# A change to a kernel

A Trainium2 kernel in raw Bass. Each change is traced through the code before it is run; then its result is given, and at the end why.

## The inputs

From the reference program:

~~~python
D_MODEL = 1024
BATCH = 1
SEQ = 256
DEPTH = 2
HEAD_DIM = 64
ROPE_THETA = 10000.0
RMS_EPS = 1e-6
QBLK = 128
NEG_INF = -1e30
GRID_W = 64
NA_HEADS = 8
NA_ROWS = 8
NA_COLS = 16
NA_WIDTH = NA_HEADS * HEAD_DIM
MLA_HEADS = 8
MLA_Q_RANK = 256
MLA_KV_RANK = 128
MLA_NOPE = 64
MLA_ROPE = 32
MLA_V = 64
DIL_PAIRS = ((128, 1), (512, 4), (2048, 16))
DIL_GROUPS = len(DIL_PAIRS)
DIL_HEADS = D_MODEL // HEAD_DIM
D_FF = 4 * D_MODEL
N_EVEN = (DEPTH + 1) // 2
N_ODD = DEPTH // 2
EVEN_IN = 3 * NA_WIDTH + MLA_Q_RANK + MLA_KV_RANK + MLA_ROPE
EVEN_MIX = NA_WIDTH + MLA_HEADS * MLA_V
ODD_IN = DIL_GROUPS * 3 * DIL_HEADS * HEAD_DIM
ODD_MIX = DIL_HEADS * HEAD_DIM
N_A = DEPTH // 2
N_B = DEPTH - N_A
MEM_LEN = 256
MEM_HEADS = 4
MEM_HEAD_DIM = D_MODEL // 8
MEM_WIDTH = MEM_HEADS * MEM_HEAD_DIM
CONV_DIM = D_MODEL
CONV_WIDTH = 3
FOX_HEADS = 8
FOX_HEAD_DIM = D_MODEL // FOX_HEADS
FOX_WIDTH = FOX_HEADS * FOX_HEAD_DIM
D_FF_2 = ((8 * D_MODEL // 3 + 255) // 256) * 256
def setup_inputs(seed=0):
    out = dict(first_inputs(seed))
    for name, value in second_inputs(seed + 1).items():
        if name != "x":
            out[name + "_2"] = value
    return out
def setup_inputs(seed=0):
    import zlib
    import numpy as np
    out = dict(_drawn_inputs(seed))
    spreads = {}
    factors = {'ev_q_norm': 3.533,
     'ffn_norm_2': 3.611,
     'mem_norm_2': 8.0,
     'kv_norm_2': 8.0,
     'final_norm_2': 2.714}
    for name, (base, spread) in spreads.items():
        noise = np.random.default_rng([zlib.crc32(name.encode()), seed]).standard_normal(out[name].shape)
        drawn = base * np.exp(spread * noise) if base else spread * noise
        out[name] = __import__('jax').numpy.asarray(drawn.astype(out[name].dtype))
    for name, factor in factors.items():
        out[name] = (out[name] * factor).astype(out[name].dtype)
    return out
~~~

## The kernel

This version passes the check below. Parts that the changes do not touch are left out, as marked.

~~~python
from contextlib import ExitStack
import numpy as np
import concourse.bass as bass
from concourse import mybir
F32 = mybir.dt.float32
F32R = mybir.dt.float32r
ALU = mybir.AluOpType
ACT = mybir.ActivationFunctionType
AXIS = mybir.AxisListType
P = 128
S = 256
TT = S // P
D = 1024
KD = D // P
CH = 2048
TCOLS = CH // KD
# ... lines 17 to 21 left out
ROWS, GRID = 4, 64
SLOTS = 6
# ... lines 24 to 31 left out
GAINS = {}
# ... lines 33 to 37 left out
    GAINS[_name] = _at
# ... lines 39 to 42 left out
        self.sem, self.n, self.dyn = sem, 0, 0
# ... lines 44 to 48 left out
def repeat(engine, n, body, counts=(), straight=False):
# ... lines 50 to 61 left out
class Plan:
    def __init__(self):
        self.stages, self.g, self.u, self.down = [], 0, 0, 0
    def add(self, kind, name, chunks=0, uses=0, **more):
        st = dict(kind=kind, name=name, g=self.g, u=self.u, n=chunks, down=self.down, **more)
        self.g += chunks
        self.u += uses
        self.down += kind == "down"
        self.stages.append(st)
# ... lines 71 to 78 stand in the diff
        p.add("natural", name, 2 * blocks, blocks, w=weight, col=col, blocks=blocks,
              ncols=ncols, **more)
    def down(name, weight, rows, scale=1.0, ncols=D, ks=2, after="x", src="h", **more):
# ... lines 82 to 93 stand in the diff
    norm("mlp0")
    up("mlp_up", w["mlp_w1"][0], 0, FF1 // TCOLS, post="relu2", dest="h")
    down("mlp_down", w["mlp_w2"][0], FF1)
    norm("mix1")
# ... lines 98 to 136 stand in the diff
    w = {
# ... lines 138 to 152 left out
    with ctx:
        def sb(name, shape, dt=F32):
            return ctx.enter_context(nc.sbuf_tensor(name, shape, dt))
        def sem(name):
            return ctx.enter_context(nc.semaphore(name))
# ... lines 158 to 175 stand in the diff
        def region(at, n):
            return U[:, at:at + n]
        H0 = 0
# ... lines 179 to 197 stand in the diff
        consts_in = sem("consts_in")
        gain_in = sem("gain_in")
        x_in, mem_in = sem("x_in"), sem("mem_in")
        raw_full = [sem("raw_full0"), sem("raw_full1")]
        w_hi = sem("w_hi")
        w_lo = sem("w_lo")
        chunk_done = sem("chunk_done")
        tile_done = sem("tile_done")
        acc_read = sem("acc_read")
        cross_out = sem("cross_out")
        h_done = sem("h_done")
        st_hi, st_lo = sem("st_hi"), sem("st_lo")
        x_new = sem("x_new")
        n_sq = sem("n_sq")
        n_rstd = sem("n_rstd")
        n_scaled = sem("n_scaled")
        n_tr = sem("n_tr")
        n_hi = sem("n_hi")
        n_lo = sem("n_lo")
        silu_out = sem("silu_out")
# ... lines 218 to 229 left out
        def head(what, h):
# ... lines 231 to 252 left out
            if what == "fox":
                q = region(RB["fox_q"] + h * S, S)
                k = region(RB["fox_k"] + h * S, S)
                v = lambda g, kt: region(RB["fox_v"] + (h // 4) * 1024 + kt * 512 + (h % 4) * P, P)
# ... lines 257 to 263 stand in the diff
            return dict(G=1, q=[q], k=[k], v=v, y=y, pb=0, scale=P ** -0.5, bias=None, R=RB, h=h)
# ... lines 265 to 267 left out
        for st in stages:
# ... lines 269 to 277 left out
            elif st["kind"] == "up" and st["dest"] == "h":
# ... lines 279 to 287 stand in the diff
                st["i"] = n_norm
# ... lines 289 to 292 left out
        for st in stages:
# ... lines 294 to 298 left out
        for n, e in enumerate(heads):
# ... lines 300 to 315 left out
            e["ptile"] = [region(e["R"]["pt"] + g * 512 if e["G"] == 3
                                 else e["R"]["pt"] + (n % 2) * 512, 512) for g in range(e["G"])]
# ... lines 318 to 330 stand in the diff
                n_glu += st["n"] // 2
# ... lines 332 to 367 left out
        def _(sp):
            sp.dma_start(X[:], a["x"][0].rearrange("(t p) n -> p t n", p=P)).then_inc(x_in, 16)
            def load(g, slot, src, ks, n):
                if not isinstance(g, int) or g >= 2:
                    sp.wait_ge(w_lo, 2 * (g - 1))
                dst = W_raw[:, slot, 0:ks * n].rearrange("p (k n) -> p k n", k=ks)
                sp.dma_start(dst, src).then_inc(raw_full[slot], 16)
            for st in stages:
                g0, n, kind = st["g"], st["n"], st["kind"]
# ... lines 377 to 387 stand in the diff
                            load(g0 + 2 * i + s, slots[s],
                                 w_[:, :, bass.ds(s * FF2 + i * TCOLS, TCOLS)], KD, TCOLS)
# ... lines 390 to 397 left out
                    def body(i):
                        for c in range(2):
                            load(g0 + 2 * i + c, slots[c],
                                 w_[:, 4 * c:4 * c + 4, bass.ds(i * 512, 512)], 4, 512)
# ... lines 402 to 412 left out
                    def body(i):
                        for s in range(2):
                            load(g0 + 2 * i + s, slots[s],
                                 w_[:, bass.ds((2 * i + s) * ks, ks), :], ks, st["ncols"])
# ... lines 417 to 424 left out
        def _(pe):
            mm, tr = nc.tensor.matmul, nc.tensor.transpose
            def chunk_ready(g):
                pe.wait_ge(w_lo, 2 * g + 2)
            def acc_free(u):
                if not isinstance(u, int) or u >= 2:
# ... lines 431 to 451 stand in the diff
                last.then_inc(chunk_done, 1)
            def three(bank, xh, xl, wh, wl, start, stop):
                mm(bank, xh, wh, start=start, stop=False)
                mm(bank, xh, wl, start=False, stop=False)
                return mm(bank, xl, wh, start=False, stop=stop)
            def natural_chunk(g, slot, pair, c, ncols):
                chunk_ready(g)
                for t in range(TT):
                    for ks in range(4):
                        k, n = 4 * c + ks, slice(ks * ncols, (ks + 1) * ncols)
                        if t == 0 and k % 2 == 0:
                            pe.wait_ge(n_lo, xn_ready + k // 2 + 1)
                        last = three(PS[:, 2 * pair + t, 0:ncols],
# ... lines 465 to 470 stand in the diff
                ncols, ks_n = st["ncols"], st["ks"]
                for t in range(TT):
                    for ks in range(ks_n):
                        x = slice(ks * S + t * P, ks * S + (t + 1) * P)
                        for b in range(2):
                            lo, hi = b * 512, min(ncols, b * 512 + 512)
                            n = slice(ks * ncols + lo, ks * ncols + hi)
                            last = three(PS[:, 4 + 2 * t + b, 0:hi - lo],
                                         SX[:, slot, 0, x], SX[:, slot, 1, x],
                                         W_hi[:, slot, n], W_lo[:, slot, n],
                                         first and ks == 0, final and ks == ks_n - 1)
# ... lines 482 to 487 stand in the diff
                g0, u0, n, kind = st["g"], st["u"], st["n"], st["kind"]
                slots, pairs = (g0 % 2, (g0 + 1) % 2), (u0 % 2, (u0 + 1) % 2)
                if kind == "forget":
# ... lines 491 to 512 stand in the diff
                        for c in range(2):
                            natural_chunk(g0 + 2 * b + c, slots[c], (u0 + b) % 2, c, st["ncols"])
                elif kind == "dilated_in":
                    def turn(i, b, q):
# ... lines 517 to 528 left out
                    def body(i):
                        for b in range(6):
                            acc_free(u0 + 6 * i + b)
                            for c in range(2):
                                natural_chunk(g0 + 12 * i + 2 * b + c, slots[c], (u0 + b) % 2, c, 512)
                            if 1 <= b <= 4:
                                turn(i, b - 1, b - 1)
# ... lines 536 to 558 left out
                elif kind == "down":
# ... lines 560 to 566 left out
                    def body(i):
                        for s in range(2):
                            down_chunk(st, g0 + 1 + 2 * i + s, staged + 2 + 2 * i + s,
                                       (g0 + 1 + s) % 2, False, False)
                    repeat(pe, mid // 2, body)
# ... lines 572 to 588 stand in the diff
                                at = (h % 2) * S + t * P
# ... lines 590 to 643 left out
        def _(act):
# ... lines 645 to 652 left out
            def ahead(g, slot):
                if not isinstance(g, int) or g + 1 < G_TOTAL:
                    split_hi(g + 1, 1 - slot)
            def cross(g, u, pair):
                act.wait_ge(chunk_done, g + 1)
                if not isinstance(u, int) or u >= 2:
# ... lines 659 to 664 stand in the diff
                elif st["each"]:
# ... lines 666 to 670 left out
                act.wait_ge(chunk_done, g - 1)
                A(SX[:, slot, 0, 0:st["ks"] * S], down_src(st, j), ACT.Copy).then_inc(st_hi, 1)
            act.dma_start(K[:, 0:P], a["const"][:, 0:P]).then_inc(first_in, 16)
            act.dma_start(G[:], a["gains"]).then_inc(first_in, 16)
            split_hi(0, 0)
            act.wait_ge(first_in, 32)
# ... lines 677 to 713 stand in the diff
                            ahead(g0 + 2 * i + s, slots[s])
# ... lines 715 to 721 stand in the diff
                elif kind == "dilated_in":
                    def keep(i, b):
                        act.wait_ge(rope_tr, 4 * i + b + 1)
                        at = i * DIL_SIZE + (DIL0 + (b // 2) * 2048 + (b % 2) * 1024)
# ... lines 726 to 728 left out
                    def body(i):
                        for b in range(6):
                            for c in range(2):
                                ahead(g0 + 12 * i + 2 * b + c, slots[c])
                            if b >= 2:
                                keep(i, b - 2)
                    repeat(act, DIL_G, body)
                elif kind == "down":
                    def body(i):
                        for s in range(2):
                            stage_hi(st, 2 * i + s, g0 + 2 * i + s, slots[s])
                            ahead(g0 + 2 * i + s, slots[s])
# ... lines 741 to 788 left out
        def _(dve):
# ... lines 790 to 794 left out
            def split_lo(g, slot):
                for h in range(2):
                    dve.wait_ge(w_hi, 2 * g + h + 1)
                    V.tensor_tensor(W_lo[:, slot, halves(slot, h)], W_raw[:, slot, halves(slot, h)],
                                    W_hi[:, slot, halves(slot, h)], ALU.subtract).then_inc(w_lo, 1)
            def ahead(g, slot):
                if not isinstance(g, int) or g + 1 < G_TOTAL:
                    split_lo(g + 1, 1 - slot)
            def add_halves(st, dst, u, pair):
                dve.wait_ge(cross_out, u - u_of(st) + cross0(st) + 1)
# ... lines 805 to 844 stand in the diff
                            dst = U[:, bass.ds(at + c * 512, 512)]
                            if st["post"] == "copy":
                                add_halves(st, dst, u0 + c, pairs[s]).then_inc(acc_read, 1)
                            else:
                                dve.wait_ge(h_done, st["h0"] + c)
                                add_halves(st, T1, u0 + c, pairs[s]).then_inc(acc_read, 1)
# ... lines 851 to 857 stand in the diff
                        dve.wait_ge(chunk_done, g0 + 2 * i + 1)
                        dve.wait_ge(h_done, st["h0"] + i)
                        add_halves(st, T1, u0 + 2 * i, pairs[0]).then_inc(acc_read, 1)
                        ahead(g0 + 2 * i + 1, slots[1])
                        dve.wait_ge(chunk_done, g0 + 2 * i + 2)
# ... lines 863 to 869 stand in the diff
                    ncols = st["ncols"]
                    for b in range(st["blocks"]):
                        for c in range(2):
                            ahead(g0 + 2 * b + c, slots[c])
                        dve.wait_ge(chunk_done, g0 + 2 * b + 2)
# ... lines 875 to 880 left out
                    def wide(table, t, lo, hi):
                        return table[:, t * 64 + lo:t * 64 + hi].unsqueeze(1).to_broadcast([P, 8, hi - lo])
# ... lines 883 to 918 left out
                elif kind == "down":
                    def body(i):
                        for s in range(2):
                            ahead(g0 + 2 * i + s, slots[s])
# ... lines 923 to 925 left out
                    for t in range(TT):
# ... lines 927 to 932 left out
                            V.scalar_tensor_tensor(X[:, t, :], y, st["scale"], X[:, t, :],
                                                   ALU.mult, ALU.add).then_inc(x_new, 1)
# ... lines 935 to 937 left out
                        else:
# ... lines 939 to 941 left out
                            V.tensor_copy(region(R["mla_v"] + t * 512, 512)
                                          .rearrange("p (h d) -> p h d", h=8),
                                          yh[:, :, 64:128]).then_inc(x_new, 1)
                    if st["after"] == "q":
                        dve.wait_ge(x_new, st["x0"] + 2)
                        for t in range(TT):
                            q = region(R["mla_qn"] + t * 768, 768).rearrange("p (h d) -> p h d", h=8)
                            rope32(q[:, :, 64:96], q[:, :, 64:96], t, 8)
# ... lines 950 to 956 stand in the diff
                    def rope32(dst, x, t, h):
# ... lines 958 to 967 left out
                    lat_s = region(R["lat_s"], 768)
# ... lines 969 to 975 stand in the diff
                                        ST[:, 4 + t:5 + t], None, ALU.mult)
                        last = V.tensor_scalar(lat_s[:, t * 384 + 256:t * 384 + 384],
# ... lines 978 to 987 stand in the diff
                    V.tensor_copy(region(R["mla_kT"], 2048)[0:96, :],
                                  PS[0:96, 0:4, :].rearrange("p b n -> p (b n)")).then_inc(mla_p, 1)
                elif kind == "forget":
                    ahead(g0, slots[0])
                    dve.wait_ge(chunk_done, g0 + 1)
# ... lines 993 to 1006 left out
                    link(V.tensor_copy(region(RB["ck"], 2048), PS[:, 4:8, :].rearrange("p b n -> p (b n)")))
# ... lines 1008 to 1032 left out
                                last = V.scalar_tensor_tensor(pr[:, t, :], sc[:, t, :], e["scale"],
                                                              region(at, S), ALU.mult, ALU.add)
# ... lines 1035 to 1038 left out
                                last = V.scalar_tensor_tensor(pr[:, t, :], sc[:, t, :], e["scale"], ck,
                                                              ALU.mult, ALU.subtract)
# ... lines 1041 to 1074 left out
                            soft(n_ + 3)
                    output(a0 + m - 1)
        @block.gpsimd
        def _(pool):
            chain = Count(pool_chain)
            chain.inc(nc.gpsimd.memset(ST[:, 62:64], -0.5))
            gains = (a["norm_final"], a["final_norm_2"])
            wide = lambda v: v.rearrange("(o n) -> o n", o=1).to_broadcast([P, D])
            def rstd(cols, width, done):
# ... lines 1084 to 1100 stand in the diff
                        view = bias.rearrange("p (r n) -> p r n", r=rows)
                        window = const("window").unsqueeze(1).to_broadcast([P, rows, GRID])
                        nc.gpsimd.tensor_tensor(view, view, window, ALU.add).then_inc(bias_ready, 1)
# ... lines 1104 to 1107 left out
                if kind == "down":
                    def body(i, js=(0, 1)):
                        for s in js:
                            j, slot = 2 * i + s, (g0 + s) % 2
                            pool.wait_ge(st_hi, staged0(st) + j + 1)
                            nc.gpsimd.tensor_tensor(SX[:, slot, 1, 0:st["ks"] * S], down_src(st, j),
                                                    SX[:, slot, 0, 0:st["ks"] * S],
                                                    ALU.subtract).then_inc(st_lo, 1)
# ... lines 1116 to 1125 stand in the diff
                    def step(ins):
# ... lines 1127 to 1147 left out
                elif kind == "dilated_in":
                    def body(i):
                        for b in range(4):
                            pool.wait_ge(acc_read, u_of(st) + 6 * i + b + 1)
                            if b >= 2:
                                pool.wait_ge(rope_tr, 4 * i + b - 1)
# ... lines 1154 to 1162 stand in the diff
    out = np.zeros((P, NCONST), np.float32)
# ... lines 1164 to 1174 left out
    col = np.arange(GRID)[None, :]
# ... lines 1176 to 1195 left out
    gains = np.concatenate(
        [cols(x["norm_mix"][0]), cols(x["norm_mix"][1]), cols(x["norm_mlp"][0]),
         cols(x["norm_mlp"][1])]
        + [cols(x["ffn_norm_2"][l, i]) for l in range(2) for i in range(2)]
        + [cols(x["mix_norm_2"][0]), cols(x["mix_norm_2"][1]), cols(x["mem_norm_2"]),
           cols(x["kv_norm_2"]), cols(x["ev_q_norm"][0]), cols(x["ev_kv_norm"][0])]
# ... lines 1202 to 1218 left out
~~~

## The check

Each version is built for the chip and then run in the instruction-level simulator with its race detector on. The run must end, and the outputs must be finite and agree with the reference within bounds. A version can fail by a data race, a semaphore race, a deadlock, NaN or inf, wrong values, a read of memory that it has not written, or a refusal by the build. The simulator fills memory that was never written with NaN and refuses most reads of bytes that still belong to an earlier tile.

## Change 1, to the kernel above

~~~diff
--- before.py
+++ after.py
@@ -71,8 +71,10 @@
         return st
 def make_plan(w):
     p = Plan()
-    def norm(gain, src="x"):
-        p.add("norm", "norm_" + gain, gain=GAINS[gain], src=src)
+    def norm(gain, fill=None):
+        fill = fill and dict(zip(("what", "l", "c"), fill))
+        p.add("norm", "norm_" + gain, *((1, 1) if fill else ()), gain=GAINS[gain], src="x",
+              fill=fill, w=fill and w["mem_w_kv"][fill["l"]])
     def up(name, weight, col, chunks, **more):
         p.add("up", name, chunks, chunks, w=weight, col=col, **more)
     def natural(name, weight, col, blocks, ncols=512, **more):
@@ -82,12 +84,17 @@
         p.add("down", name, rows // (ks * P), 0, w=weight, scale=scale, ncols=ncols, ks=ks,
               after=after, src=src, **more)
     norm("mix0")
-    up("na_qk", w["ev_w_in"], 0, 4, post="copy", dest="na_qk")
-    natural("na_v", w["ev_w_in"], 1024, 1, dest="na_v")
     natural("latent", w["ev_w_in"], 1536, 1, ncols=416, dest="latent")
     p.add("mla_in", "mla_in")
+    p.add("mem_scale", "mem_scale")
+    up("na_qk", w["ev_w_in"], 0, 2, post="copy", dest="na_qk")
+    p.add("mla_turn", "mla_turn")
+    p.add("mem_turn", "mem_turn", 0, 2, gain=GAINS["mem"])
+    up("na_qk", w["ev_w_in"], 512, 1, post="copy", dest="na_qk", at=1024)
     down("uq", w["ev_w_uq"], 256, ncols=768, after="q", src="c")
+    up("na_qk", w["ev_w_in"], 768, 1, post="copy", dest="na_qk", at=1536)
     down("ukv", w["ev_w_ukv"], 128, ks=1, after="kv", src="c")
+    natural("na_v", w["ev_w_in"], 1024, 1, dest="na_v")
     p.add("mla_qk", "mla_qk")
     p.add("attend", "even", what=[("na", h) for h in range(8)] + [("mla", h) for h in range(8)])
     down("ev_o", w["ev_w_o"], 1024)
@@ -98,39 +105,36 @@
     p.add("dilated_in", "dilated_in", DIL_G * 12, DIL_G * 6, w=w["od_w_in"])
     p.add("attend", "dilated", what=[("dil", h) for h in range(DIL_H)])
     down("od_o", w["od_w_o"], 1024)
-    norm("mlp1")
+    norm("mlp1", ("k", 0, 0))
     up("mlp_up", w["mlp_w1"][1], 0, FF1 // TCOLS, post="relu2", dest="h")
     down("mlp_down", w["mlp_w2"][1], FF1)
-    p.add("final", "norm_final", out=False)
-    norm("mem", src="mem")
-    for l in range(2):
-        up("mem_k", w["mem_w_kv"][l], 0, 2, post="copy", dest=f"mem_k{l}")
-        natural("mem_v", w["mem_w_kv"][l], 512, 1, dest=f"mem_v{l}")
+    p.add("final", "norm_final", 1, 1, out=False, fill=dict(what="v", l=0, c=0),
+          w=w["mem_w_kv"][0])
     for l in range(2):
         if l == 1:
-            norm("kv")
+            norm("kv", ("k", 1, 1))
             up("fox_k", w["w_kvf"], 0, 4, post="copy", dest="fox_k")
             natural("fox_v", w["w_kvf"], 1024, 2, dest="fox_v")
             p.add("forget", "forget", 1, 1, w=w["w_kvf"], col=2048)
-        norm(f"ffn{l}0")
+        norm(f"ffn{l}0", ("k", 0, 1) if l == 0 else ("v", 1, 0))
         p.add("glu", "glu", 2 * FF2 // TCOLS, 2 * FF2 // TCOLS, w=w["ffn_gu"][l][0])
         down("ffn_down", w["ffn_down"][l][0], FF2, scale=0.5)
-        norm(f"bmix{l}")
+        norm(f"bmix{l}", ("v", l, 1))
         if l == 0:
             p.add("conv", "conv", 12, 12, w=w["a_w_in"])
-            up("mem_q", w["a_w_in"], 3072, 2, post="copy", dest="mem_q")
+            up("mem_q", w["a_w_in"], 3072, 2, post="copy", dest="mem_q0")
             p.add("attend", "memory0", what=[("mem0", h) for h in range(4)])
             down("a_out", w["a_w_out"], 1536)
         else:
             up("fox_q", w["b_w_q"], 0, 4, post="copy", dest="fox_q")
-            up("mem_q", w["b_w_q"], 1024, 2, post="copy", dest="mem_q")
+            up("mem_q", w["b_w_q"], 1024, 2, post="copy", dest="mem_q1")
             p.add("attend", "fox",
                   what=[("fox", h) for h in range(8)] + [("mem1", h) for h in range(4)])
             down("b_out", w["b_w_out"], 1536)
-        norm(f"ffn{l}1")
+        norm(f"ffn{l}1", ("k", 1, 0) if l == 0 else None)
         p.add("glu", "glu", 2 * FF2 // TCOLS, 2 * FF2 // TCOLS, w=w["ffn_gu"][l][1])
         down("ffn_down", w["ffn_down"][l][1], FF2, scale=0.5)
-    p.add("final", "final_norm", out=True)
+    p.add("final", "final_norm", out=True, fill=None)
     return p
 def build_program(nc, a, out):
     blocked = lambda m: m.rearrange("(k p) n -> p k n", p=P)
@@ -158,18 +162,17 @@
         W_raw = sb("W_raw", [P, 2, CH])
         W_hi = sb("W_hi", [P, 2, CH], F32R)
         W_lo = sb("W_lo", [P, 2, CH], F32R)
+        XM = sb("XM", [P, KD, 2, S], F32R)
         XN = sb("XN", [P, KD, 2, S], F32R)
         SX = sb("SX", [P, 2, 2, 2 * S], F32R)
         X = sb("X", [P, TT, D])
         K = sb("K", [P, NCONST])
         G = sb("G", [P, NGAIN])
-        GF = sb("GF", [P, D])
         T = sb("T", [P, 2048])
         T0 = T[:, 0:1024].rearrange("p (u n) -> p u n", u=2)
         T1, T2 = T[:, 1024:1536], T[:, 1536:2048]
-        T3 = sb("T3", [P, 512])
         ST = sb("ST", [P, 64])
-        U = sb("U", [P, 25088])
+        U = sb("U", [P, 23040])
         PS = ctx.enter_context(nc.psum_tensor("PS", [P, 8, 512], F32))
         const = lambda name: K[:, CONST[name][0]:CONST[name][1]]
         ident = const("ident")
@@ -179,19 +182,23 @@
         XS = region(0, 2 * D).rearrange("p (t n) -> p t n", t=TT)
         R = dict(na_qk=2048, na_v=4096, mla_qn=5120, mla_kn=6656, latent=8192, lat_s=9024,
                  c=9792, mla_v=10560, mla_qT=11584, mla_kT=13632, na_bias=15680,
-                 sm=18752, pt=21824)
-        DIL0, DIL_SIZE = 2048, 6144
+                 sm=18752, pt=19776, mem=20800, kpe=22848)
+        MEM = region(R["mem"], 2 * D).rearrange("p (t n) -> p t n", t=TT)
+        KPE = region(R["kpe"], TT * 32)
+        DIL0, DIL_SIZE = H0, 6144
         RD = dict(sm=DIL0 + DIL_G * DIL_SIZE, pt=DIL0 + DIL_G * DIL_SIZE + 3072)
         rope_m1 = region(RD["sm"], 1024)
         rope_m2 = region(RD["sm"] + 1024, 1024)
         rope_out = region(RD["sm"] + 2048, 2048).rearrange("p (b n) -> p b n", b=2)
-        RB = dict(mem=18944, mem_k0=7680, mem_k1=8704, mem_v0=9728, mem_v1=10752, fox_k=11776,
-                  fox_v=13824, fox_q=15872, mem_q=17920, ck=18944, sm=20992, pt=24064)
-        MEM = region(RB["mem"], 2 * D).rearrange("p (t n) -> p t n", t=TT)
-        conv_b = region(RB["fox_v"], 1024).rearrange("p (c n) -> p c n", c=2)
-        conv_cu = region(RB["fox_v"] + 1024, 2 * (S + 2)).rearrange("p (f t) -> p f t", f=2)
-        conv_acc = region(RB["fox_v"] + 1664, 512).rearrange("p (f t) -> p f t", f=2)
-        conv_tap = region(RB["fox_v"] + 2176, 512).rearrange("p (f t) -> p f t", f=2)
+        RB = dict(mem_k0=8192, mem_k1=9216, mem_v0=10240, mem_v1=11264, fox_k=12288,
+                  fox_v=14336, fox_q=16384, ck=18432, sm=20992, pt=22016)
+        RB["mem_q0"], RB["mem_q1"] = RB["fox_q"], RB["mem_k0"]
+        T3 = region(RB["sm"], 512)
+        GF = region(RB["pt"], D)
+        conv_b = region(RB["fox_k"], 1024).rearrange("p (c n) -> p c n", c=2)
+        conv_cu = region(RB["fox_k"] + 1024, 2 * (S + 2)).rearrange("p (f t) -> p f t", f=2)
+        conv_acc = region(RB["fox_k"] + 1664, 512).rearrange("p (f t) -> p f t", f=2)
+        conv_tap = region(RB["fox_k"] + 2176, 512).rearrange("p (f t) -> p f t", f=2)
         dest_at = dict(R, **{k: RB[k] for k in RB if k not in ("sm", "pt")}, h=H0)
         v_layout = lambda at, blk: region(at + blk * 1024, 1024)
         first_in = sem("first_in")
@@ -257,7 +264,7 @@
                 y = region(H0 + h * S, S)
                 return dict(G=1, q=[q], k=[k], v=v, y=y, pb=0, scale=P ** -0.5, bias="fox", R=RB, h=h)
             l = int(what[3])
-            q = region(RB["mem_q"] + h * S, S)
+            q = region(RB[f"mem_q{l}"] + h * S, S)
             k = region(RB[f"mem_k{l}"] + h * S, S)
             v = lambda g, kt: region(RB[f"mem_v{l}"] + kt * 512 + h * P, P)
             y = region(H0 + (8 + h) * S, S)
@@ -279,9 +286,9 @@
                 h_count += st["n"]
             elif st["kind"] == "glu":
                 h_count += st["n"] // 2
-            elif st["kind"] == "mla_in":
+            elif st["kind"] == "mla_turn":
                 h_count += 3
-            elif st["kind"] == "norm":
+            elif st["kind"] in ("norm", "mem_scale"):
                 st["i"] = n_norm
                 n_norm += 1
             elif st["kind"] == "final":
@@ -318,13 +325,18 @@
             e["mx"] = ST[:, 8 + 8 * (n % 3):10 + 8 * (n % 3)]
             e["z"] = ST[:, 10 + 8 * (n % 3):12 + 8 * (n % 3)]
             e["rz"] = ST[:, 12 + 8 * (n % 3):14 + 8 * (n % 3)]
-        k_norm = n_glu = n_staged = n_cross = 0
+        k_norm = k_turn = n_glu = n_staged = n_cross = 0
         for n, st in enumerate(stages):
+            if st["kind"] in ("norm", "mem_turn"):
+                st["turn"] = k_turn
+                k_turn += 1
             if st["kind"] == "norm":
                 st["k"] = k_norm
                 k_norm += 1
+            if st["kind"] == "mem_turn":
+                xm_ready = st["u"] + 2
             st["cross0"] = n_cross
-            if st["kind"] in ("up", "glu", "conv"):
+            if st["kind"] in ("up", "glu", "conv") or (st.get("fill") or {}).get("what") == "k":
                 n_cross += st["n"]
             if st["kind"] == "glu":
                 st["silu0"] = n_glu
@@ -377,11 +389,17 @@
                 w_ = st.get("w")
                 slots = (g0 % 2, (g0 + 1) % 2)
                 if kind == "up":
-                    def body(i):
-                        for s in range(2):
+                    def body(i, ss=(0, 1)):
+                        for s in ss:
                             load(g0 + 2 * i + s, slots[s],
                                  w_[:, :, bass.ds(st["col"] + (2 * i + s) * TCOLS, TCOLS)], KD, TCOLS)
-                    repeat(sp, n // 2, body, straight=g0 == 0)
+                    repeat(sp, n // 2, body)
+                    if n % 2:
+                        body(n // 2, (0,))
+                elif kind in ("norm", "final") and st["fill"]:
+                    f = st["fill"]
+                    col = (512 if f["what"] == "v" else 0) + f["c"] * TCOLS
+                    load(g0, slots[0], w_[:, :, col:col + TCOLS], KD, TCOLS)
                 elif kind == "glu":
                     def body(i):
                         for s in range(2):
@@ -431,21 +449,23 @@
                     pe.wait_ge(acc_read, u - 1)
             def wT(tile, slot, k, fb):
                 return tile[:, slot, k * TCOLS + fb * P:k * TCOLS + (fb + 1) * P]
-            def up_chunk(g, u, slot, pair):
+            def up_chunk(g, u, slot, pair, xn=XN, first=True):
                 chunk_ready(g)
                 acc_free(u)
+                if xn is XM:
+                    pe.wait_ge(acc_read, xm_ready)
                 for fb in range(2):
                     bank = PS[:, 2 * pair + fb, :]
                     for k in range(KD):
-                        if fb == 0 and slot == slots[0] and k % 2 == 0:
+                        if fb == 0 and first and xn is XN and k % 2 == 0:
                             pe.wait_ge(n_lo, xn_ready + k // 2 + 1)
-                        both = XN[:, k, :, :].rearrange("p a t -> p (a t)")
+                        both = xn[:, k, :, :].rearrange("p a t -> p (a t)")
                         if k == 0:
                             mm(bank, wT(W_hi, slot, k, fb), both, start=True, stop=False)
-                            mm(bank[:, S:], wT(W_lo, slot, k, fb), XN[:, k, 0, :],
+                            mm(bank[:, S:], wT(W_lo, slot, k, fb), xn[:, k, 0, :],
                                start=False, stop=False)
                         else:
-                            mm(bank[:, S:], wT(W_lo, slot, k, fb), XN[:, k, 0, :],
+                            mm(bank[:, S:], wT(W_lo, slot, k, fb), xn[:, k, 0, :],
                                start=False, stop=False)
                             last = mm(bank, wT(W_hi, slot, k, fb), both, start=False,
                                       stop=k == KD - 1)
@@ -465,6 +485,21 @@
                                      XN[:, k, 0, t * P:(t + 1) * P], XN[:, k, 1, t * P:(t + 1) * P],
                                      W_hi[:, slot, n], W_lo[:, slot, n], k == 0, k == KD - 1)
                 last.then_inc(chunk_done, 1)
+            def fill_chunk(st):
+                g, u = st["g"], st["u"]
+                if st["fill"]["what"] == "k":
+                    up_chunk(g, u, g % 2, u % 2, XM)
+                    return
+                chunk_ready(g)
+                acc_free(u)
+                pe.wait_ge(acc_read, xm_ready)
+                for t in range(TT):
+                    for k in range(KD):
+                        n = slice(k * TCOLS, (k + 1) * TCOLS)
+                        last = three(PS[:, 2 * (u % 2) + t, 0:TCOLS],
+                                     XM[:, k, 0, t * P:(t + 1) * P], XM[:, k, 1, t * P:(t + 1) * P],
+                                     W_hi[:, g % 2, n], W_lo[:, g % 2, n], k == 0, k == KD - 1)
+                last.then_inc(chunk_done, 1)
             def down_chunk(st, g, staged, slot, first, final):
                 chunk_ready(g)
                 pe.wait_ge(st_lo, staged)
@@ -482,6 +517,13 @@
                     if final and t == 0:
                         last.then_inc(tile_done, 1)
                 last.then_inc(chunk_done, 1)
+            def turn_xs(bank, blocks):
+                for b in blocks:
+                    for k in (2 * b, 2 * b + 1):
+                        for t in range(TT):
+                            at = (k % 2) * S + t * P
+                            last = tr(PS[:, bank + b, at:at + P], XS[:, t, k * P:(k + 1) * P], ident)
+                    last.then_inc(n_tr, 1)
             staged = 0
             pe.wait_ge(first_in, 32)
             for st in stages:
@@ -491,22 +533,28 @@
                     pe.wait_ge(consts_in, 16)
                 if kind == "norm":
                     i = st["i"]
+                    if st["fill"]:
+                        fill_chunk(st)
                     pe.wait_ge(n_scaled, 2 * i_norm(st) + 2)
-                    for b in range(4):
-                        for k in (2 * b, 2 * b + 1):
-                            for t in range(TT):
-                                at = (k % 2) * S + t * P
-                                last = tr(PS[:, 4 + b, at:at + P], XS[:, t, k * P:(k + 1) * P], ident)
-                        last.then_inc(n_tr, 1)
+                    turn_xs(4, range(4))
                     xn_ready = 4 * st["k"]
+                elif kind == "final" and st["fill"]:
+                    fill_chunk(st)
+                elif kind == "mem_turn":
+                    pe.wait_ge(n_scaled, 4)
+                    for b in range(2):
+                        acc_free(u0 + b)
+                        turn_xs(2 * pairs[b] - 2 * b, (2 * b, 2 * b + 1))
                 elif kind in ("up", "glu"):
-                    def body(i):
-                        for s in range(2):
-                            up_chunk(g0 + 2 * i + s, u0 + 2 * i + s, slots[s], pairs[s])
-                    repeat(pe, n // 2, body, straight=g0 == 0)
+                    def body(i, ss=(0, 1)):
+                        for s in ss:
+                            up_chunk(g0 + 2 * i + s, u0 + 2 * i + s, slots[s], pairs[s], first=s == 0)
+                    repeat(pe, n // 2, body)
+                    if n % 2:
+                        body(n // 2, (0,))
                 elif kind == "conv":
                     for c in range(n):
-                        up_chunk(g0 + c, u0 + c, (g0 + c) % 2, (u0 + c) % 2)
+                        up_chunk(g0 + c, u0 + c, (g0 + c) % 2, (u0 + c) % 2, first=c == 0)
                 elif kind == "natural":
                     for b in range(st["blocks"]):
                         acc_free(u0 + b)
@@ -572,17 +620,17 @@
                     for j in range(1 + mid // 2 * 2, n):
                         down_chunk(st, g0 + j, staged + j + 1, (g0 + j) % 2, False, j == n - 1)
                     staged += n
-                elif kind == "mla_in":
-                    pe.wait_ge(acc_read, u0)
+                elif kind == "mla_turn":
                     pe.wait_ge(mla_p, 1)
                     lat = region(R["lat_s"], 768)
                     for b in range(3):
                         for t in range(TT):
-                            last = tr(PS[:, b // 2, (b % 2) * S + t * P:(b % 2) * S + (t + 1) * P],
+                            last = tr(PS[:, 4 + b // 2, (b % 2) * S + t * P:(b % 2) * S + (t + 1) * P],
                                       lat[:, t * 384 + b * P:t * 384 + (b + 1) * P], ident)
                     last.then_inc(mla_t, 1)
                 elif kind == "mla_qk":
                     pe.wait_ge(mla_p, 2)
+                    pe.wait_ge(acc_read, u0)
                     for src, bank in ((R["mla_qn"], 4), (R["mla_kn"], 0)):
                         for h in range(8):
                             for t in range(TT):
@@ -659,6 +707,13 @@
                     act.wait_ge(acc_read, u - 1)
                 A(T0[:, pair, :].rearrange("p (f t) -> p f t", f=2),
                   PS[:, 2 * pair:2 * pair + 2, S:2 * S], ACT.Copy).then_inc(cross_out, 1)
+            def round_xs(st, dst, bank, blocks):
+                for b in blocks:
+                    act.wait_ge(n_tr, 4 * st["turn"] + b + 1)
+                    for k in (2 * b, 2 * b + 1):
+                        last = A(dst[:, k, 0, :], PS[:, bank + b, (k % 2) * S:(k % 2 + 1) * S],
+                                 ACT.Copy, scale=G[:, st["gain"] + k:st["gain"] + k + 1])
+                    last.then_inc(n_hi, 1)
             def stage_hi(st, j, g, slot):
                 if st["src"] == "c":
                     act.wait_ge(h_done, st["h0"])
@@ -677,37 +732,39 @@
             for st in stages:
                 g0, u0, n, kind = st["g"], st["u"], st["n"], st["kind"]
                 slots, pairs = (g0 % 2, (g0 + 1) % 2), (u0 % 2, (u0 + 1) % 2)
-                if kind in ("norm", "final"):
+                if kind in ("norm", "final", "mem_scale"):
                     i = i_norm(st)
-                    src = MEM if st.get("src") == "mem" else X
-                    if st.get("src") == "mem":
+                    src = MEM if kind == "mem_scale" else X
+                    if kind == "mem_scale":
                         act.wait_ge(mem_in, 16)
-                        act.wait_ge(x_new, st["x0"])
                     elif st["x0"] == 0:
                         act.wait_ge(x_in, 16)
                     for t in range(TT):
-                        if st.get("src") != "mem" and st["x0"]:
+                        if kind != "mem_scale" and st["x0"]:
                             act.wait_ge(x_new, st["x0"] - 1 + t)
                         if i:
                             act.wait_ge(n_scaled, 2 * i)
                         A(XS[:, t, :], src[:, t, :], ACT.Square,
                           accum_out=ST[:, t:t + 1]).then_inc(n_sq, 1)
+                    if st.get("fill"):
+                        ahead(g0, slots[0])
                     if kind == "norm":
-                        for b in range(4):
-                            act.wait_ge(n_tr, 4 * st["k"] + b + 1)
-                            if b == 0:
-                                act.wait_ge(chunk_done, g0) if g0 else None
-                            for k in (2 * b, 2 * b + 1):
-                                last = A(XN[:, k, 0, :], PS[:, 4 + b, (k % 2) * S:(k % 2 + 1) * S],
-                                         ACT.Copy, scale=G[:, st["gain"] + k:st["gain"] + k + 1])
-                            last.then_inc(n_hi, 1)
+                        act.wait_ge(chunk_done, g0) if g0 else None
+                        round_xs(st, XN, 4, range(4))
+                    if st.get("fill") and st["fill"]["what"] == "k":
+                        cross(g0, u0, pairs[0])
+                elif kind == "mem_turn":
+                    for b in range(2):
+                        round_xs(st, XM, 2 * pairs[b] - 2 * b, (2 * b, 2 * b + 1))
                 elif kind in ("up", "conv", "natural"):
-                    def body(i):
-                        for s in range(2):
+                    def body(i, ss=(0, 1)):
+                        for s in ss:
                             ahead(g0 + 2 * i + s, slots[s])
                             if kind != "natural":
                                 cross(g0 + 2 * i + s, u0 + 2 * i + s, pairs[s])
                     repeat(act, n // 2, body, straight=g0 == 0)
+                    if n % 2:
+                        body(n // 2, (0,))
                 elif kind == "glu":
                     def body(i):
                         for s in range(2):
@@ -715,7 +772,7 @@
                             if s == 1:
                                 act.wait_ge(acc_read, u_of(st) + 2 * i + 1)
                                 act.wait_ge(h_done, st["h0"] + i)
-                                A(T3[:], T1, ACT.Silu).then_inc(silu_out, 1)
+                                A(T3, T1, ACT.Silu).then_inc(silu_out, 1)
                             cross(g0 + 2 * i + s, u0 + 2 * i + s, pairs[s])
                     A(ST[:, 60:61], G[:, 0:1], ACT.Silu)
                     repeat(act, n // 2, body)
@@ -805,40 +862,58 @@
                 return V.tensor_tensor(dst.rearrange("p (f t) -> p f t", f=2),
                                        PS[:, 2 * pair:2 * pair + 2, 0:S],
                                        T0[:, pair, :].rearrange("p (f t) -> p f t", f=2), ALU.add)
+            def rest_xs(st, dst, bank, b):
+                dve.wait_ge(n_hi, 4 * st["turn"] + b + 1)
+                for k in (2 * b, 2 * b + 1):
+                    last = V.scalar_tensor_tensor(
+                        dst[:, k, 1, :], PS[:, bank, (k % 2) * S:(k % 2 + 1) * S],
+                        G[:, st["gain"] + k:st["gain"] + k + 1], dst[:, k, 0, :],
+                        ALU.mult, ALU.subtract)
+                return last
             split_lo(0, 0)
             dve.wait_ge(first_in, 32)
             silu_n = 0
             for st in stages:
                 g0, u0, n, kind = st["g"], st["u"], st["n"], st["kind"]
                 slots, pairs = (g0 % 2, (g0 + 1) % 2), (u0 % 2, (u0 + 1) % 2)
-                if kind in ("norm", "final"):
+                if kind in ("norm", "final", "mem_scale"):
                     i = i_norm(st)
-                    src = MEM if st.get("src") == "mem" else X
+                    src = MEM if kind == "mem_scale" else X
                     if kind == "final":
                         dve.wait_ge(gain_in, 16 * (st["f"] + 1))
                     for t in range(TT):
                         dve.wait_ge(n_rstd, 2 * i + t + 1)
+                        V.tensor_scalar(XS[:, t, :], src[:, t, :], ST[:, t:t + 1], None,
+                                        ALU.mult).then_inc(n_scaled, 1)
                         if kind == "final":
-                            V.tensor_scalar(XS[:, t, :], X[:, t, :], ST[:, t:t + 1], None,
-                                            ALU.mult).then_inc(n_scaled, 1)
                             dve.wait_ge(n_scaled, 2 * i + t + 1)
-                            V.tensor_tensor(X[:, t, :], XS[:, t, :], GF[:], ALU.mult).then_inc(x_new, 1)
-                        else:
-                            V.tensor_scalar(XS[:, t, :], src[:, t, :], ST[:, t:t + 1], None,
-                                            ALU.mult).then_inc(n_scaled, 1)
+                            V.tensor_tensor(X[:, t, :], XS[:, t, :], GF, ALU.mult).then_inc(x_new, 1)
+                    if st.get("fill"):
+                        ahead(g0, slots[0])
                     if kind == "norm":
                         for b in range(4):
-                            dve.wait_ge(n_hi, 4 * st["k"] + b + 1)
-                            for k in (2 * b, 2 * b + 1):
-                                last = V.scalar_tensor_tensor(
-                                    XN[:, k, 1, :], PS[:, 4 + b, (k % 2) * S:(k % 2 + 1) * S],
-                                    G[:, st["gain"] + k:st["gain"] + k + 1], XN[:, k, 0, :],
-                                    ALU.mult, ALU.subtract)
-                            last.then_inc(n_lo, 1)
+                            rest_xs(st, XN, 4 + b, b).then_inc(n_lo, 1)
+                    if st.get("fill"):
+                        f = st["fill"]
+                        at = RB[f"mem_{f['what']}{f['l']}"]
+                        if f["what"] == "k":
+                            add_halves(st, region(at + f["c"] * 512, 512), u0, pairs[0]
+                                       ).then_inc(acc_read, 1)
+                        else:
+                            dve.wait_ge(chunk_done, g0 + 1)
+                            dst = region(at, 1024).rearrange("p (t n) -> p t n", t=2)
+                            V.tensor_copy(dst[:, :, f["c"] * TCOLS:(f["c"] + 1) * TCOLS],
+                                          PS[:, 2 * pairs[0]:2 * pairs[0] + 2, 0:TCOLS]
+                                          ).then_inc(acc_read, 1)
+                elif kind == "mem_turn":
+                    for b in range(4):
+                        last = rest_xs(st, XM, 2 * pairs[b // 2] + b % 2, b)
+                        if b % 2:
+                            last.then_inc(acc_read, 1)
                 elif kind == "up":
-                    at = dest_at[st["dest"]]
-                    def body(i):
-                        for s in range(2):
+                    at = dest_at[st["dest"]] + st.get("at", 0)
+                    def body(i, ss=(0, 1)):
+                        for s in ss:
                             g, c = g0 + 2 * i + s, 2 * i + s
                             ahead(g, slots[s])
                             dve.wait_ge(chunk_done, g + 1)
@@ -851,7 +926,9 @@
                                 dve.wait_ge(acc_read, u0 + c + 1)
                                 V.scalar_tensor_tensor(dst, T1, 0.0, T1, ALU.max,
                                                        ALU.mult).then_inc(h_done, 1)
-                    repeat(dve, n // 2, body, straight=g0 == 0)
+                    repeat(dve, n // 2, body)
+                    if n % 2:
+                        body(n // 2, (0,))
                 elif kind == "glu":
                     def body(i):
                         ahead(g0 + 2 * i, slots[0])
@@ -863,7 +940,7 @@
                         add_halves(st, T2, u0 + 2 * i + 1, pairs[1]).then_inc(acc_read, 1)
                         dve.wait_ge(acc_read, u0 + 2 * i + 2)
                         dve.wait_ge(silu_out, silu0(st) + i + 1)
-                        V.tensor_tensor(U[:, bass.ds(H0 + i * 512, 512)], T3[:], T2,
+                        V.tensor_tensor(U[:, bass.ds(H0 + i * 512, 512)], T3, T2,
                                         ALU.mult).then_inc(h_done, 1)
                     repeat(dve, n // 2, body)
                 elif kind == "natural":
@@ -950,7 +1027,7 @@
                     if st["after"] == "kv":
                         for t in range(TT):
                             kn = region(R["mla_kn"] + t * 768, 768).rearrange("p (h d) -> p h d", h=8)
-                            last = V.tensor_copy(kn[:, :, 64:96], T3[:, t * 32:(t + 1) * 32]
+                            last = V.tensor_copy(kn[:, :, 64:96], KPE[:, t * 32:(t + 1) * 32]
                                                  .unsqueeze(1).to_broadcast([P, 8, 32]))
                         last.then_inc(mla_p, 1)
                 elif kind == "mla_in":
@@ -969,7 +1046,7 @@
                     dve.wait_ge(consts_in, 16)
                     dve.wait_ge(mla_r, 2)
                     for t in range(TT):
-                        rope32(T3[:, t * 32:(t + 1) * 32].unsqueeze(1),
+                        rope32(KPE[:, t * 32:(t + 1) * 32].unsqueeze(1),
                                lat[:, t * 416 + 384:t * 416 + 416].unsqueeze(1), t, 1)
                     for t in range(TT):
                         V.tensor_scalar(lat_s[:, t * 384:t * 384 + 256], lat[:, t * 416:t * 416 + 256],
@@ -978,10 +1055,11 @@
                                                lat[:, t * 416 + 256:t * 416 + 384],
                                                ST[:, 6 + t:7 + t], None, ALU.mult)
                     last.then_inc(mla_p, 1)
+                elif kind == "mla_turn":
                     dve.wait_ge(mla_t, 1)
                     for b in range(3):
                         col = GAINS["q_norm"] + b if b < 2 else GAINS["ckv_norm"]
-                        V.tensor_scalar(region(R["c"] + b * S, S), PS[:, b // 2, (b % 2) * S:(b % 2 + 1) * S],
+                        V.tensor_scalar(region(R["c"] + b * S, S), PS[:, 4 + b // 2, (b % 2) * S:(b % 2 + 1) * S],
                                         G[:, col:col + 1], None, ALU.mult).then_inc(h_done, 1)
                 elif kind == "mla_qk":
                     dve.wait_ge(mla_t, 3)
@@ -1084,17 +1162,18 @@
                 chain.inc(nc.gpsimd.tensor_scalar(cols, cols, 1.0 / width, EPS, ALU.mult, ALU.add))
                 pool.wait_ge(pool_chain, chain.value())
                 nc.gpsimd.tensor_tensor(cols, cols, ST[:, 62:62 + cols.shape[1]], ALU.pow).then_inc(done, 1)
+            pool.wait_ge(x_in, 16)
+            pool.dma_start(MEM, a["mem_2"][0].rearrange("(t p) n -> p t n", p=P)).then_inc(mem_in, 16)
             for st in stages:
                 g0, n, kind = st["g"], st["n"], st["kind"]
-                if kind in ("norm", "final"):
+                if kind in ("norm", "final", "mem_scale"):
                     for t in range(TT):
                         pool.wait_ge(n_sq, 2 * i_norm(st) + t + 1)
                         rstd(ST[:, t:t + 1], D, n_rstd)
-                    if st["i"] == 0:
+                    if kind == "norm" and st["i"] == 0:
                         pool.dma_start(K[:, P:], a["const"][:, P:]).then_inc(consts_in, 16)
                         bias = region(R["na_bias"], NA_H * SLOTS * GRID)
                         pool.dma_start(bias, a["na_bias"]).then_inc(bias_in, 16)
-                        pool.dma_start(GF[:], wide(gains[0])).then_inc(gain_in, 16)
                         pool.wait_ge(bias_in, 16)
                         pool.wait_ge(consts_in, 16)
                         rows = NA_H * SLOTS
@@ -1116,10 +1195,9 @@
                     repeat(pool, n // 2, body)
                     if n % 2:
                         body(n // 2, (0,))
-                    if st["name"] == "od_o":
+                    if st["name"] in ("od_o", "b_out"):
                         pool.wait_ge(x_new, st["x0"] + 2)
-                        pool.dma_start(MEM, a["mem_2"][0].rearrange("(t p) n -> p t n", p=P)
-                                       ).then_inc(mem_in, 16)
+                        pool.dma_start(GF, wide(gains[st["name"] == "b_out"])).then_inc(gain_in, 16)
                 elif kind == "conv":
                     Pg = nc.gpsimd
                     T2v = [t.rearrange("p (f t) -> p f t", f=2) for t in (T1, T2)]
@@ -1154,9 +1232,6 @@
                             nc.gpsimd.tensor_tensor(rope_out[:, b % 2, :], rope_m1, rope_m2,
                                                     ALU.add).then_inc(rope_sum, 1)
                     repeat(pool, DIL_G, body)
-                elif kind == "final" and not st["out"]:
-                    pool.wait_ge(x_new, st["x0"] + 2)
-                    pool.dma_start(GF[:], wide(gains[1])).then_inc(gain_in, 16)
 def _constants():
     p, k = np.arange(P), np.arange(S)
     tokens = np.arange(S).reshape(TT, P)
~~~

### Trace

1. Hunks, in order.
- Plan: `norm` gains `fill` (1 chunk, 1 use). `mem_scale`, `mla_turn`, `mem_turn` (0 chunks, 2 uses) are new. `na_qk` is cut into 2+1+1 chunks and `na_v` moves after `ukv`. The memory K/V stages become eight fills in norms and `norm_final`.
- Buffers: `XM` is added; `GF` and `T3` move into `U`; `U` falls to 23040; `R`, `RD`, `RB`, `DIL0` are remapped; `mem_q` becomes `mem_q0`/`mem_q1`.
- Counters: `turn`, `xm_ready`, `cross0`, `h_count`, `i`.
- SP: odd `up`, fill loads. PE: `up_chunk(xn, first)`, `fill_chunk`, `turn_xs`, `mla_turn` on banks 4 and 5. ACT: `round_xs`. DVE: `rest_xs`, fill evacuation, `KPE`. Pool: early MEM load, GF loads after `od_o` and `b_out`.

2. Numbering at the start. Latent has g 0,1 and u 0; `na_qk` g 2,3, u 1,2; `mem_turn` u 3,4; `na_qk` g 4, u 5; `uq` g 5 (256 rows, ks 2); `na_qk` g 6, u 6; `ukv` g 7; `na_v` g 8,9, u 7. DVE raises `acc_read` in exactly this order, so values 1..8 match u 0..7. `mla_qk` waits `acc_read >= u0` = 8, which frees banks 0 to 3.

3. `repeat` with zero trips: a one-chunk `up` calls `repeat(..., 0, body)` and then `body(0, (0,))`. Is zero handled? Pool's retained `repeat(pool, n // 2, body)` already runs with n = 1 for `ukv`, so that call form was exercised. The first stage is now `natural`: ACT keeps `straight=g0 == 0`, and PE and DVE loop statically. SP's natural load is left out.

4. XS for memory. `mem_scale` has i = 1. ACT overwrites `XS` with Square; can PE still be transposing mix0? ACT's `round_xs` waited `n_tr` up to 4 earlier in its queue, so those reads are finished. `n_scaled >= 2` covers ST and DVE. Pool raises `n_rstd` 3,4, DVE `n_scaled` 3,4, and PE's `pe.wait_ge(n_scaled, 4)` matches. Printed writes before `mem_turn` go to 2048 and up (`na_qk` 2048..3071, `c` 9792..10559), so XS stays whole.

5. `mem_turn` banks. pairs = (1, 0). PE uses bank 2-0+b for b 0,1: banks 2,3; then 0-2+b for b 2,3: banks 0,1. ACT uses the same expression, and DVE's `2 * pairs[b // 2] + b % 2` gives 2,3,0,1. `acc_free(3)` waits 2 (u 1 released) and `acc_free(4)` waits 3 (u 2 released). `turn` = 1 makes `n_tr` and `n_hi` run 5..8, while `n_lo` keeps the separate `k`. The two `acc_read` increments give `xm_ready` = 5, which every fill awaits before reading XM.

6. `mla_turn` dropped its `acc_read` wait but moved to banks 4 and 5. Their last reader was DVE's mix0 `rest_xs`; latent's matmuls waited all four `n_lo`. Next, `uq` writes bank 4: DVE reads precede `h_done`, ACT's `stage_hi` waits `h_done` at `h0`, then Pool's `st_lo`, then PE. The `h0` assignment line is left out; `h_count += 3` has moved to `mla_turn`, which precedes `uq`.

7. SX reuse: `uq` and `ukv` both take slot 1 now. `stage_hi` for g = 7 waits `chunk_done >= 6`, so chunk 5 has finished reading. `ukv`'s bank wait against `uq`'s readers is in lines left out.

8. Fills, taking `norm_mlp1`. PE needs `w_lo` for g0, split by the preceding down's `ahead`. ACT does the Squares, `ahead(g0)` and waits `chunk_done >= g0`, then `round_xs`, then `cross` for g0. PE does the fill, then the transposes after `n_scaled`. DVE scales, splits, finishes XN, then evacuates. Does anything circle? PE's fill depends only on earlier DVE releases; ACT's XN wait names earlier chunks only. No cycle. The `acc_free` of the second `up` chunk that follows is satisfied after evacuation.

9. Fill contents. Column c*256 of K gives `mem_k + c*512`, heads 2c and 2c+1. V reads columns 512 + c*256 and writes t*512 + c*256, as the head code reads `kt * 512 + h * P`. Each V bank starts once at k = 0 and accumulates 256 columns, within the one-bank limit that the Trainium skill's PSUM page states. Both layer-0 halves land before `memory0`: k0 in mlp1, k1 in ffn00, v0 in `norm_final`, v1 in bmix0. Layer 1 lands in ffn01, kv, ffn10 and bmix1, before fox.

10. The map. FF1's h is 16*512 = 8192 columns, ending where `mem_k0` begins. FF2's h is 5632. `mem_q1` reuses `mem_k0` after `memory0`. conv ends at 12288+2176+512 = 14976, before any fox write. MEM is 20800..22847 and KPE 22848..22911, both below 23040. `T3` lies inside MEM's range but its printed uses are in glu, long after `mem_turn`. `GF` at 22016 fits exactly.

11. GF. The first load follows `x_new >= x0 + 2` of `od_o`, hence all dilated attention using 21504..23039. No attend lies between it and `norm_final`. The second follows `b_out`. `gain_in` reaches 16 and 32, matching `16 * (f + 1)`; the boolean tuple index is valid.

12. `DIL0 = H0` puts attention output over group 0's q. `keep` stores q at 0..2047, two heads per 256 columns. A 16-head output also fills 2048 columns. If y has the same head layout, each write follows that head's PV matmul, behind its score matmul on PE. The dil `y` line is left out.

13. `R` and `RB` shrink `sm` from 3072 to 1024 columns. Does a one-group head fit? One `pr` is 2*256 = 512 columns, so two buffers need exactly 1024; a three-group head needs 1536, twice 3072, as RD keeps. A fixed stride of 1536, or three buffers, would hit `pt`. The `pr` address line is left out, so this stays open without a printed contradiction.

14. Space: XM adds 16384 bytes; GF, T3 and U give back 4096+2048+8192 = 14336. Growth is 2048 bytes. The total cannot be formed because NCONST is unseen.

15. Weighing: every printed count, bank and address closes. The riskiest new accesses are XM's banks 0 to 3, closed by `acc_free(u0 + b)` and `pe.wait_ge(acc_read, xm_ready)`, and the shrunken `sm`, which rests on an unseen stride. The forecast is that the version passes; should it fail, a collision in `sm`/`pt` would be the likeliest cause.

Verdict before the run: it passes the check (chance of passing: 76 in 100).

### Result

The version read memory that it had not written, or went out of bounds.

~~~text
RuntimeError: Attempt to read data for sbuf tensor W_raw (id: 6) accessed memory that's partially uninitialized
~~~

## Trying a fix

The message says that an instruction read `W_raw` where part of it had never been written; it names no column. The change makes `natural("latent", w["ev_w_in"], 1536, 1, ncols=416, dest="latent")` the first stage. Each of its two chunks fills 4 * 416 = 1664 of a slot's `CH` = 2048 columns. The split, by `halves(slot, h)`, likely covers all 2048, so `split_hi(0, 0)` meets 384 unwritten columns, and slot 1 does so next. Before, `na_qk` chunks of 8 * 256 = 2048 columns came first, so narrower chunks later met only stale but written data. A repair can write columns 1664 to 2047 of both slots before ACT's first split. Padding there keeps the new stage order; a wider load would pass the end of the 1952-column weight. Later narrow chunks need nothing.

~~~diff
--- before.py
+++ after.py
@@ -223,4 +223,5 @@
         n_lo = sem("n_lo")
         silu_out = sem("silu_out")
+        raw_pad = sem("raw_pad")
         rope_in, rope_sum = sem("rope_in"), sem("rope_sum")
         rope_tr, rope_kept = sem("rope_tr"), sem("rope_kept")
@@ -728,4 +729,5 @@
             act.dma_start(K[:, 0:P], a["const"][:, 0:P]).then_inc(first_in, 16)
             act.dma_start(G[:], a["gains"]).then_inc(first_in, 16)
+            act.wait_ge(raw_pad, 1)
             split_hi(0, 0)
             act.wait_ge(first_in, 32)
@@ -1156,4 +1158,5 @@
         def _(pool):
             chain = Count(pool_chain)
+            nc.gpsimd.memset(W_raw[:, :, 4 * 416:CH], 0.0).then_inc(raw_pad, 1)
             chain.inc(nc.gpsimd.memset(ST[:, 62:64], -0.5))
             gains = (a["norm_final"], a["final_norm_2"])
~~~

Pool zeroes the tails without touching the columns that the two latent loads write. ACT waits for that, DVE's split follows `w_hi`, and SP's loads of chunks 2 and 3 follow `w_lo`, so all later accesses are ordered. PE reads no padded column. No SBUF is added, only one semaphore. The remaining risk is a second fault hidden by this early stop, in the moved buffers, the `sm` stride or the fills; it outweighs the patch's own risk. Chance of passing: 66 in 100.

The patched version passed the check.

The run confirms that the padding removes the read that the checker refused, and no second fault showed. By the printed code the padding only quiets the check: the padded columns reach no product, so the program computes the same results as before; the patched version was not run on a chip. It gives up no part of the change, but ACT's first split now waits for Pool. The cause calls `latent` "the first stage"; `norm("mix0")` stands before it, and `latent` is the first stage with chunks. The 1664 columns per load and the split's full width rest on left-out lines, the second marked as likely.

## Why change 1 failed

The rule is the checker's: no read of unwritten bytes by an instruction such as this split, whether or not the values are used. What protected the split before was that the wide `na_qk` chunks came first and filled both slots. By the code a chip would not be harmed (not run): PE multiplies only columns below `4 * ncols` of a `natural` chunk, and later wide loads rewrite the tail before PE uses it.

The trace in hindsight. No step asked whether the first `W_raw` load fills what the first split reads. Step 2 had the needed fact, "Latent has g 0,1 and u 0", but used it only for `acc_read` counts. Step 3 noted "The first stage is now `natural`", examined `straight`, and closed with "SP's natural load is left out". The effect of a narrow stage at the front was weighed only for loop form and numbering.

The printed code pointed otherwise: `0:ks * n` in `load`, `ncols=416`, `CH = 2048`, and a `split_lo` without a width argument. 1664 against 2048 was available before the run. Step 15's "every printed count, bank and address closes" was therefore false: this count had not been taken, and it does not close.

Step 13's open doubt about `sm` and `pt`, named in step 15 as the likeliest failure, was misplaced: the patched version keeps that layout and passes the check. The recounted sums in steps 10 and 14 hold.

To carry over. When stages are reordered around a reused staging buffer, compare the columns written by the first load into each slot with the columns read by the first fixed-width operation on it. A wider stage that formerly ran first may have been what initialised the tail.
